# Gate scheduling in the hybrid block: early gate count, loading of the second-chunk operand, pooled-mix scratch and order of the first leftover gate units

A Trainium2 kernel in Tile, reviewed for correctness before it was run.

## The reference

~~~python
import jax, jax.numpy as jnp
from jax import lax
import numpy as np
D_MODEL = 1024
BATCH = 1
SEQ = 1024
DEPTH = 1
CHUNK = 64
POOL_GROUPS = 4
POOL_WINDOWS = (2, 4, 8, 16)
POOL_WIDTH = D_MODEL // 2
POOL_GROUP_DIM = POOL_WIDTH // POOL_GROUPS
SB_HEAD_DIM = 64
SB_HEADS = D_MODEL // 128
SB_WIDTH = SB_HEADS * SB_HEAD_DIM
SB_BLOCK = 128
MEM_LEN = 256
X_HEADS = 4
X_HEAD_DIM = D_MODEL // 16
X_WIDTH = X_HEADS * X_HEAD_DIM
N_BRANCHES = 3
D_FF = -(-8 * D_MODEL // (3 * 256)) * 256
RMS_EPS = 1e-6
IN_WIDTH = POOL_WIDTH + 3 * SB_WIDTH + X_WIDTH + N_BRANCHES * D_MODEL
kernel_name = "hybrid_pool_stickbreak_memx_block"
def rmsnorm(x, g):
    xf = x.astype(jnp.float32)
    y = xf * lax.rsqrt(jnp.mean(xf * xf, axis=-1, keepdims=True) + RMS_EPS) * g.astype(jnp.float32)
    return y.astype(x.dtype)
def pool_mixer(p, w_mix, scale):
    b, s, _ = p.shape
    pg = p.astype(jnp.float32).reshape(b, s, POOL_GROUPS, POOL_GROUP_DIM)
    c = jnp.concatenate([jnp.zeros((b, 1, POOL_GROUPS, POOL_GROUP_DIM), jnp.float32),
                         jnp.cumsum(pg, axis=1)], axis=1)
    windows = jnp.array(POOL_WINDOWS, jnp.int32)
    t1 = jnp.arange(1, s + 1, dtype=jnp.int32)[:, None]
    lo = jnp.maximum(t1 - windows[None, :], 0)
    g_idx = jnp.arange(POOL_GROUPS, dtype=jnp.int32)[None, :]
    c_lo = c[:, lo, g_idx]
    count = jnp.minimum(t1, windows[None, :]).astype(jnp.float32)
    mixed = (c[:, 1:] - c_lo) / count[None, :, :, None] - pg
    mixed = mixed.astype(p.dtype)
    y = jnp.einsum('bsgc,gcd->bsgd', mixed, w_mix)
    return y.reshape(b, s, POOL_WIDTH) * scale
def stick_breaking_attention(q, k, v):
    b, s, h, dh = q.shape
    nb = s // SB_BLOCK
    scale = 1.0 / float(np.sqrt(dh))
    kf = k.astype(jnp.float32).transpose(0, 2, 1, 3)
    vf = v.astype(jnp.float32).transpose(0, 2, 1, 3)
    qb = q.astype(jnp.float32).transpose(0, 2, 1, 3).reshape(b, h, nb, SB_BLOCK, dh)
    qb = qb.transpose(2, 0, 1, 3, 4)
    key_pos = jnp.arange(s, dtype=jnp.int32)[None, :]
    def one_block(args):
        q_blk, bi = args
        z = jnp.einsum('bhqd,bhkd->bhqk', q_blk, kf) * scale
        qpos = bi * SB_BLOCK + jnp.arange(SB_BLOCK, dtype=jnp.int32)[:, None]
        mask = key_pos < qpos
        log1m = jnp.where(mask, jax.nn.log_sigmoid(-z), 0.0)
        excl = lax.cumsum(log1m, axis=3, reverse=True) - log1m
        a = jnp.where(mask, jnp.exp(jax.nn.log_sigmoid(z) + excl), 0.0)
        return jnp.einsum('bhqk,bhkd->bhqd', a, vf)
    out = lax.map(one_block, (qb, jnp.arange(nb, dtype=jnp.int32)))
    out = out.transpose(1, 0, 3, 2, 4).reshape(b, s, h * dh)
    return out.astype(q.dtype)
def memory_cross_attention(q, mem_n, w_mem_kv):
    b, s = q.shape[:2]
    m = mem_n.shape[1]
    kv = (mem_n @ w_mem_kv).reshape(b, m, 2, X_HEADS, X_HEAD_DIM)
    mk, mv = kv[:, :, 0], kv[:, :, 1]
    scores = jnp.einsum('bshd,bmhd->bhsm', q.astype(jnp.float32), mk.astype(jnp.float32))
    p = jax.nn.softmax(scores / float(np.sqrt(X_HEAD_DIM)), axis=-1)
    out = jnp.einsum('bhsm,bmhd->bshd', p, mv.astype(jnp.float32))
    return out.reshape(b, s, X_WIDTH).astype(q.dtype)
def setup_inputs(seed: int = 0) -> dict:
    key = jax.random.key(seed)
    ks = jax.random.split(key, 20)
    f32 = jnp.float32
    def nrm(k, shape, fan_in):
        return jax.random.normal(k, shape, f32) * (fan_in ** -0.5)
    def gain(k, shape):
        return 1.0 + 0.02 * jax.random.normal(k, shape, f32)
    L = DEPTH
    return {
        "x": jax.random.normal(ks[0], (BATCH, SEQ, D_MODEL), f32),
        "mem": jax.random.normal(ks[1], (BATCH, MEM_LEN, D_MODEL), f32),
        "norm_mix_pre": gain(ks[2], (L, D_MODEL)),
        "w_in": nrm(ks[3], (L, D_MODEL, IN_WIDTH), D_MODEL),
        "w_pool_mix": nrm(ks[4], (L, POOL_GROUPS, POOL_GROUP_DIM, POOL_GROUP_DIM), POOL_GROUP_DIM),
        "pool_scale": gain(ks[5], (L, POOL_WIDTH)),
        "w_pool_o": nrm(ks[6], (L, POOL_WIDTH, D_MODEL), POOL_WIDTH),
        "w_sb_o": nrm(ks[7], (L, SB_WIDTH, D_MODEL), SB_WIDTH),
        "norm_mem": gain(ks[8], (L, D_MODEL)),
        "w_mem_kv": nrm(ks[9], (L, D_MODEL, 2 * X_WIDTH), D_MODEL),
        "w_x_o": nrm(ks[10], (L, X_WIDTH, D_MODEL), X_WIDTH),
        "w_out": nrm(ks[11], (L, D_MODEL, D_MODEL), D_MODEL),
        "norm_mix_post": gain(ks[12], (L, D_MODEL)),
        "norm_ffn_pre": gain(ks[13], (L, D_MODEL)),
        "w_ffn_in": nrm(ks[14], (L, D_MODEL, 2 * D_FF), D_MODEL),
        "w_ffn_out": nrm(ks[15], (L, D_FF, D_MODEL), D_FF),
        "norm_ffn_post": gain(ks[16], (L, D_MODEL)),
    }
def reference(x, mem, norm_mix_pre, w_in, w_pool_mix, pool_scale, w_pool_o, w_sb_o,
              norm_mem, w_mem_kv, w_x_o, w_out, norm_mix_post, norm_ffn_pre,
              w_ffn_in, w_ffn_out, norm_ffn_post):
    b, s, d = x.shape
    h = x
    for l in range(DEPTH):
        n = rmsnorm(h, norm_mix_pre[l])
        proj = n @ w_in[l]
        o0 = POOL_WIDTH
        o1 = o0 + 3 * SB_WIDTH
        o2 = o1 + X_WIDTH
        p_in = proj[..., :o0]
        qkv = proj[..., o0:o1].reshape(b, s, 3, SB_HEADS, SB_HEAD_DIM)
        xq = proj[..., o1:o2].reshape(b, s, X_HEADS, X_HEAD_DIM)
        gates = jax.nn.sigmoid(proj[..., o2:].astype(jnp.float32)).reshape(b, s, N_BRANCHES, d)
        y_pool = pool_mixer(p_in, w_pool_mix[l], pool_scale[l]) @ w_pool_o[l]
        y_sb = stick_breaking_attention(qkv[:, :, 0], qkv[:, :, 1], qkv[:, :, 2]) @ w_sb_o[l]
        mem_n = rmsnorm(mem, norm_mem[l])
        y_x = memory_cross_attention(xq, mem_n, w_mem_kv[l]) @ w_x_o[l]
        merged = (gates[:, :, 0] * y_pool.astype(jnp.float32)
                  + gates[:, :, 1] * y_sb.astype(jnp.float32)
                  + gates[:, :, 2] * y_x.astype(jnp.float32)).astype(h.dtype)
        h = h + rmsnorm(merged @ w_out[l], norm_mix_post[l])
        n2 = rmsnorm(h, norm_ffn_pre[l])
        gu = n2 @ w_ffn_in[l]
        ff = (jax.nn.silu(gu[..., :D_FF]) * gu[..., D_FF:]) @ w_ffn_out[l]
        h = h + rmsnorm(ff, norm_ffn_post[l])
    return h
_drawn_inputs = setup_inputs
def setup_inputs(seed=0):
    import zlib
    import numpy as np
    out = dict(_drawn_inputs(seed))
    spreads = {}
    factors = {'norm_mix_pre': 2.971,
     'pool_scale': 11.564,
     'norm_mem': 8.0,
     'norm_mix_post': 3.515,
     'norm_ffn_pre': 3.311,
     'norm_ffn_post': 17.547}
    for name, (base, spread) in spreads.items():
        noise = np.random.default_rng([zlib.crc32(name.encode()), seed]).standard_normal(out[name].shape)
        drawn = base * np.exp(spread * noise) if base else spread * noise
        out[name] = __import__('jax').numpy.asarray(drawn.astype(out[name].dtype))
    for name, factor in factors.items():
        out[name] = (out[name] * factor).astype(out[name].dtype)
    return out
~~~

## The kernel before

This version passed the check below.

Parts that the change does not touch are left out, as marked.

~~~python
from contextlib import ExitStack
import concourse.bass as bass
import concourse.tile as tile
from concourse import mybir
from concourse.masks import make_identity
from concourse._compat import with_exitstack
F32 = mybir.dt.float32
F32R = mybir.dt.float32r
AF = mybir.ActivationFunctionType
ALU = mybir.AluOpType
PSUM = bass.MemoryType.PSUM
P = 128
D = 1024
KT = D // P
S = 1024
C = 512
NC = S // C
MEM = 256
NH = 8
HD = 64
XH = 4
DFF = 2816
NFF = DFF // P
EPS = 1e-6
SCALE = 0.125
LEAD = 8
HOLD = 3
EARLY = 3
PAIRED = 6
FILL_FIRST = 4
FILL_LAST = 8
TB = C // P
G_PRE, G_MEM, G_FPRE, G_POOL = 0, 8, 16, 24
@with_exitstack
def hybrid_block(
    ctx: ExitStack,
    tc: tile.TileContext,
    x: bass.AP,
    x_rows: bass.AP,
    mem: bass.AP,
    gains: bass.AP,
    post: bass.AP,
    w_pool: bass.AP,
    w_pool_l: bass.AP,
    w_q: bass.AP,
    w_k: bass.AP,
    w_v: bass.AP,
    w_xq: bass.AP,
    w_gate: bass.AP,
    w_mix: bass.AP,
    w_pool_o: bass.AP,
    w_sb_o: bass.AP,
    w_mk: bass.AP,
    w_mv: bass.AP,
    w_x_o: bass.AP,
    w_out: bass.AP,
    w_ffn_in: bass.AP,
    w_ffn_out: bass.AP,
    out: bass.AP,
):
    nc = tc.nc
    const = ctx.enter_context(tc.tile_pool(name="const", bufs=1))
    act = ctx.enter_context(tc.tile_pool(name="act", bufs=32))
    wpool = ctx.enter_context(tc.tile_pool(name="w", bufs=6))
    ap_ = ctx.enter_context(tc.tile_pool(name="a", bufs=16))
    b1p = ctx.enter_context(tc.tile_pool(name="b1", bufs=8))
    b2p = ctx.enter_context(tc.tile_pool(name="b2", bufs=8))
    cp = ctx.enter_context(tc.tile_pool(name="c", bufs=12))
    dp = ctx.enter_context(tc.tile_pool(name="d", bufs=6))
    rp = ctx.enter_context(tc.tile_pool(name="r", bufs=4))
    small = ctx.enter_context(tc.tile_pool(name="small", bufs=3))
    dram = ctx.enter_context(tc.tile_pool(name="dram", bufs=1, space=bass.MemoryType.DRAM))
    pa = ctx.enter_context(tc.tile_pool(name="pa", bufs=3, space=PSUM))
    pz = ctx.enter_context(tc.tile_pool(name="pz", bufs=2, space=PSUM))
    pt = ctx.enter_context(tc.tile_pool(name="pt", bufs=2, space=PSUM))
    pv = ctx.enter_context(tc.tile_pool(name="pv", bufs=1, space=PSUM))
    def t_act():
        return act.tile([P, C], F32R, tag="act", name="act")
    def t_a(dt=F32):
        return ap_.tile([P, C], dt, tag="a", name="a")
    def t_b1(dt=F32):
        return b1p.tile([P, C], dt, tag="b1", name="b1")
    def t_b2(dt=F32):
        return b2p.tile([P, C], dt, tag="b2", name="b2")
    def t_c(dt=F32):
        return cp.tile([P, C + 16], dt, tag="c", name="c")
    def t_d(dt=F32):
        return dp.tile([P, C + 16], dt, tag="d", name="d")
    def t_g():
        return small.tile([P, C], F32, tag="g", name="g", bufs=2)
    def t_r(dt=F32):
        return rp.tile([P, C + 16], dt, tag="r", name="r")
    def load(dst, src, queue=nc.sync):
        if dst.dtype == F32R and queue is not nc.gpsimd:
            dst, src = dst.bitcast(F32), src.bitcast(F32)
        tc.keep_in_program_order(queue.dma_start(dst, src))
    def ps_a():
        return pa.tile([P, C], F32, tag="pa", name="pa")
    def ps_z():
        return pz.tile([P, C], F32, tag="pz", name="pz")
    def ps_t():
        return pt.tile([P, C], F32, tag="pt", name="pt")
    def ps_v():
        return pv.tile([P, C], F32, tag="pv", name="pv")
    g_sb = const.tile([P, 28], F32, name="g_sb")
    nc.gpsimd.dma_start(g_sb, gains)
    ident = const.tile([P, P], F32, name="ident")
    make_identity(nc, ident)
    ones = const.tile([P, P], F32, name="ones")
    nc.vector.memset(ones, 1.0)
    mhalf = const.tile([P, 4], F32, name="mhalf")
    nc.vector.memset(mhalf, -0.5)
    zero = const.tile([P, 1], F32, name="zero")
    nc.vector.memset(zero, 0.0)
    warm = const.tile([P, 1], F32, name="warm")
# ... lines 116 to 119 left out
    rcnt = const.tile([P, 16], F32, name="rcnt")
# ... lines 121 to 124 left out
    def split(src, n=C, lo=nc.vector, into=None):
        ws = wpool.tile([P, C], F32, tag="ws", name="ws", bufs=3)
        load(ws[:, :n], src)
        if into is None:
            wh = wpool.tile([P, C], F32R, tag="wh", name="wh", bufs=5)
            wl = wpool.tile([P, C], F32R, tag="wl", name="wl", bufs=5)
# ... lines 131 to 143 left out
    def inv_root(v, n):
        r = small.tile([P, 4], F32, tag="rc", name="rc")
        nc.gpsimd.tensor_tensor(r[:, :n], v[:, :n], mhalf[:, :n], ALU.pow)
        return r
    def rms_rows(ssum, width, pc, dst):
# ... lines 149 to 153 left out
        v = small.tile([P, 4], F32, tag="rv", name="rv")
        nc.vector.tensor_scalar(v[:, :nb], pc[:, :nb], 1.0 / D, EPS, ALU.mult, ALU.add)
        r = inv_root(v, nb)
        diag = t_r()
        for b in range(nb):
            nc.vector.tensor_scalar(
# ... lines 160 to 166 left out
    xgl = [[None] * NC for _ in range(KT)]
    ssum = [t_r()[:, :C] for _ in range(NC)]
    pp = [[ps_a(), ps_a()], [ps_a(), ps_z()], [ps_z(), ps_v()], [None, None]]
    w_units = [None] * KT
# ... lines 171 to 177 left out
    for k in range(KT):
        for c in range(NC):
            if c == 0:
                xr = act.tile([P, C], F32, tag="act", name="act")
                xs.append(xr)
            else:
                xr = t_d()[:, :C]
            load(xr, x[k, c])
            if c == 0:
                w_units[k] = split(w_pool[k], 3 * P)
            nc.scalar.activation(xgh[k][c], xr, AF.Copy, scale=gain(G_PRE, k))
            xgl[k][c] = (t_b1 if k < 4 else t_b2)(F32R)
            nc.vector.scalar_tensor_tensor(
                xgl[k][c], xr, gain(G_PRE, k), xgh[k][c].bitcast(F32), ALU.mult, ALU.subtract
# ... lines 192 to 200 left out
    HK = KT // 2
    A = {n: [None] * HK for n in ("11", "12", "21", "22", "S1", "S2", "S3", "S4")}
    def parts(src, hi, lo, eng=nc.vector):
        nc.scalar.copy(hi, src)
        eng.tensor_sub(lo, src, hi.bitcast(F32))
        return hi, lo
    def normed_x(k, c, t, kept=False):
        if not kept:
            load(t, x[k, c])
        nc.vector.scalar_tensor_tensor(t, t, gain(G_PRE, k), rbc[c], ALU.mult, ALU.mult)
# ... lines 211 to 216 left out
    for q in range(4):
        h, l = t_act(), t_act()
        for i in range(2):
            k, s = 2 * q + i, slice(i * MEM, (i + 1) * MEM)
# ... lines 221 to 230 left out
    for c in range(NC):
        rb = t_r()[:, :C]
        rms_rows(ssum[c], C, pc[:, c * TB : (c + 1) * TB], rb)
        rbc.append(rb)
        pool_step(4 + c)
        if c == 1:
            first_mk = [split(w_mk[0, half]) for half in range(2)]
            first_gate = [t_g(), t_g()]
            for half in range(2):
                load(first_gate[half], w_gate[KT, half])
        else:
            for q in range(HK):
                A["11"][q] = parts(normed_x(q, 0, xs[q], True), t_act(), t_act())
    for q in range(4):
        sq = t_c()[:, :C]
# ... lines 246 to 253 left out
    for q in range(HK):
        A["12"][q] = parts(normed_x(q + HK, 0, xs[q + HK], True), t_act(), t_act())
    raw_d = [
        [dram.tile([P, C], F32, name=f"raw{g}{c}") for c in range(NC)] for g in range(4)
# ... lines 258 to 291 left out
    def split_v(ps, n_heads, dst, scale=None):
        v = dst.rearrange("p (a b d) -> p a b d", b=4, d=HD)[:, : n_heads // 2]
        pv_ = ps[:, : n_heads * HD].rearrange("p (a b d) -> p a b d", b=2, d=HD)
        if scale is None:
            nc.scalar.copy(v[:, :, 0:4:3, :], pv_)
            nc.vector.tensor_sub(v[:, :, 1:3, :], pv_, v[:, :, 0:4:3, :].bitcast(F32))
# ... lines 298 to 304 left out
    def add_halves(ps, n, e, dst):
        own, other = (slice(0, HD), slice(HD, P)) if e == 0 else (slice(HD, P), slice(0, HD))
        t = small.tile([P, MEM], F32, tag="t", name="t", bufs=2)
# ... lines 308 to 311 left out
    for p in range(2):
# ... lines 313 to 320 left out
        mk = small.tile([P, MEM], F32, tag="t", name="t", bufs=2)
# ... lines 322 to 330 left out
                bs = slice(b * P, (b + 1) * P)
                mm3(
                    pmv[b][:, :MEM], mnh[k][:, bs], mnl[k][:, bs], wh[:, s], wl[:, s],
                    k == 0, k == KT - 1,
                )
    for b in range(2):
        split_v(pmv[b], XH, mv[b], rm[:, b : b + 1])
    def w_parts(u, lo=nc.vector):
        wh = wpool.tile([P, C], F32R, tag="wh", name="wh", bufs=5)
        wl = wpool.tile([P, C], F32R, tag="wl", name="wl", bufs=5)
        return parts(u, wh, wl, lo)
    def product(ps, w, a, first=False):
        wh, wl = w
        for q in range(HK):
            qs = slice(q * P, (q + 1) * P)
            ah, al = A[a][q]
            mm3(ps, wh[:, qs], wl[:, qs], ah, al, first and q == 0, q == HK - 1, not first)
    def copied(ps):
        t = t_c()[:, :C]
        nc.scalar.copy(t, ps)
        return t
    def aside():
        if background:
            background.pop(0)()
    background = []
    def quarters(src, m):
        raw = [[None, None], [None, None]]
        for h, i in ((0, 0), (1, 0), (0, 1), (1, 1)):
            raw[h][i] = t_b2()
            load(raw[h][i], src[m + i, h])
        return raw
    def opening(raw, sink, other=ps_a):
        (b11, b12), (b21, b22) = raw
        X, Y = ps_a(), other()
        product(X, w_parts(b11), "11", True)
        p1 = copied(X)
        product(Y, w_parts(b21), "12", True)
        nc.vector.tensor_add(p1, Y, p1)
        sink(0, 0, p1)
        return X
    def pairs(jobs, raws=None):
        raws = raws or [jobs[0][0]()]
        ahead = len(raws)
        opened = [opening(raws[j], jobs[j][1], (ps_a, ps_z)[j]) for j in range(ahead)]
        for j, (_, sink) in enumerate(jobs):
            (b11, b12), (b21, b22) = raws[j]
            if len(raws) == j + 1 < len(jobs):
                raws.append(jobs[j + 1][0]())
            X, Y = opened[j], ps_a()
            t = b11
            nc.vector.tensor_sub(t, b12, t)
            product(Y, w_parts(t), "S1", True)
            s5 = copied(Y)
            aside()
            nc.vector.tensor_sub(t, b22, t)
            product(X, w_parts(t), "S2")
            s2 = copied(X)
            product(Y, w_parts(b22), "S4")
            nc.vector.tensor_add(s2, Y, s2)
            sink(0, 1, s2)
            aside()
            nc.vector.tensor_sub(b12, b22, b12)
            product(X, w_parts(b12), "S3")
            nc.vector.tensor_add(s5, X, s5)
            sink(1, 1, s5)
            nc.vector.tensor_sub(b21, b21, t)
            if len(opened) == j + 1 < len(jobs):
                opened.append(opening(raws[j + 1], jobs[j + 1][1]))
            product(X, w_parts(b21), "22")
            sink(1, 0, X)
            aside()
    gated = [
        [[dram.tile([P, C], F32, name=f"gt{b}{m}{c}") for c in range(NC)] for m in range(KT)]
        for b in range(3)
    ]
    def to_gate(b, m):
        def sink(c, i, t):
            u = t_g() if c == 1 and i == 0 else t
            nc.scalar.activation(u, t, AF.Sigmoid)
            nc.gpsimd.dma_start(gated[b][m + i][c], u)
        return sink
    gate_accs = {}
    def gate_step(t, half, c, w):
        wh, wl = w
        if half == 0:
            gate_accs[t, c] = ps_a()
        for q in range(HK):
            qs = slice(q * P, (q + 1) * P)
            ah, al = A[("1", "2")[c] + ("1", "2")[half]][q]
            mm3(
                gate_accs[t, c], wh[:, qs], wl[:, qs], ah, al,
                half == 0 and q == 0, half == 1 and q == HK - 1,
            )
        if half == 1:
            gt = t_g()
            nc.scalar.activation(gt, gate_accs.pop((t, c)), AF.Sigmoid)
            nc.gpsimd.dma_start(gated[t // KT][t % KT][c], gt)
    def early(m):
        for half in range(2):
            w = w_parts(first_gate[half]) if m == 0 else split(w_gate[KT + m, half])
            gate_step(KT + m, half, 0, w)
    early(0)
    sums, a22 = [None] * HK, [None] * HK
    for q in range(HK):
        room = t_d if q < 3 else t_r
        sums[q], a22[q] = normed_x(q, 1, room()[:, :C]), normed_x(q + HK, 1, room()[:, :C])
        nc.vector.tensor_add(sums[q], sums[q], a22[q])
        A["S1"][q] = parts(sums[q], t_act(), t_act())
    xq_raws = [quarters(w_xq, 0)]
    early(1)
    xq_raws.append(quarters(w_q, 0))
    early(2)
    for q in range(HK):
        nc.vector.tensor_sub(sums[q], sums[q], xs[q])
        A["S2"][q] = parts(sums[q], t_a(F32R), t_a(F32R))
    for q in range(HK):
        u = xs[q + HK]
        nc.vector.tensor_sub(u, u, sums[q])
        A["S4"][q] = parts(u, t_a(F32R), t_a(F32R))
    for q in range(HK):
        nc.vector.tensor_sub(sums[q], a22[q], sums[q])
        A["S3"][q] = parts(sums[q], t_b1(F32R), t_b1(F32R))
    for q in range(HK):
        A["22"][q] = parts(a22[q], t_act(), t_act())
    def part_tiles(name, n):
        return [
            [[dram.tile([P, C], F32R, name=f"{name}{p}{c}{i}") for i in range(2)] for c in range(NC)]
            for p in range(n)
        ]
    xq_d, q_d, k_d = part_tiles("xq", 2), part_tiles("q", 4), part_tiles("k", 4)
    def to_parts(dst, m):
        def sink(c, i, t):
            hi, lo = parts(t, t_d(F32R)[:, :C], t_d(F32R)[:, :C])
            for u, d in zip((hi, lo), dst[m + i][c]):
                nc.gpsimd.dma_start(d, u)
        return sink
    def stacked(dst, src, e):
        r = slice(e * HD, (e + 1) * HD)
        load(dst[:HD], src[e][r])
        load(dst[HD:], src[1 - e][r])
    def twice(dst, src, e):
        for half in (slice(0, HD), slice(HD, P)):
            load(dst[half], src[e * HD : (e + 1) * HD])
    xo_d = [
        [[dram.tile([P, C], F32R, name=f"xo{p}{c}{i}") for i in range(2)] for c in range(NC)]
        for p in range(2)
    ]
    def scores(h, t2):
        if t2 == 0:
            xq[h] = [t_r(F32R)[:, :C] for _ in range(NC)]
            for c in range(NC):
                stacked(xq[h][c], xq_d[h // 2][c], h % 2)
        ms = slice(h % 2 * MEM, (h % 2 + 1) * MEM)
        z, ew = ps_z(), t_c()[:, :C]
        st = small.tile([P, 8], F32, tag="st", name="st")
# ... lines 486 to 503 left out
    def recalled(h, ew, dst):
        ptr = ps_t()
        for i in range(2):
            for b in range(2):
# ... lines 508 to 511 left out
                )
        ah, al = t_d(F32R)[:, :C], t_d(F32R)[:, :C]
        split_ps(ah, al, ptr)
        po = ps_v()
# ... lines 516 to 525 left out
    def recall(n):
        def step():
# ... lines 528 to 530 left out
            if n % 8 == 0:
                xo[:] = [t_g() for _ in range(NC)]
            if n + 1 < len(units):
                ready[n + 1] = scores(*units[n + 1])
            recalled(h, ready.pop(n), xo[t2 // 2][:, (t2 % 2) * MEM : (t2 % 2 + 1) * MEM])
            if n % 8 == 7:
                for c in range(NC):
                    oh, ol = parts(xo[c], t_d(F32R)[:, :C], t_d(F32R)[:, :C])
                    nc.gpsimd.dma_start(xo_d[h // 2][c][0], oh)
                    nc.gpsimd.dma_start(xo_d[h // 2][c][1], ol)
        return step
    ph = [[None] * NC for _ in range(4)]
    pl = [[None] * NC for _ in range(4)]
    ph_d = part_tiles("ph", 4)
    def pooled(g, c):
        def step():
            win = 2 << g
            p_in = t_c()
            load(p_in[:, :C], raw_d[g][c])
            if c == 1:
                nc.vector.memset(p_in[:, C:], 0.0)
            else:
                load(p_in[:, C:], raw_d[g][1][:, :16])
                nc.vector.tensor_mul(p_in[:, C:], p_in[:, C:], rbc[1][:, :16])
            nc.vector.tensor_mul(p_in[:, :C], p_in[:, :C], rbc[c])
            s = p_in
            step_, width = 1, C + 16
            while step_ < win:
                width -= step_
                nxt = t_c()
                nc.vector.tensor_add(nxt[:, :width], s[:, :width], s[:, step_ : step_ + width])
                s = nxt
                step_ *= 2
            e = slice(C - win + 1, C)
            if c == 1:
                fix = small.tile([P, 16], F32, tag="fix", name="fix")
                nc.vector.tensor_mul(fix[:, : win - 1], s[:, e], rcnt[:, 17 - win :])
            mixed = s[:, :C]
            nc.vector.scalar_tensor_tensor(
                mixed, mixed, 1.0 / win, p_in[:, :C], ALU.mult, ALU.subtract
            )
            if c == 1:
                nc.vector.tensor_sub(mixed[:, e], fix[:, : win - 1], p_in[:, e])
            mh, ml = parts(mixed, t_d(F32R)[:, :C], t_d(F32R)[:, :C])
            pm = ps_v()
            gs = slice(g * P, (g + 1) * P)
            mm3(pm, mix_h[:, gs], mix_l[:, gs], mh, ml, True, True)
            hi, lo = t_d(F32R)[:, :C], t_d(F32R)[:, :C]
            nc.scalar.activation(hi, pm, AF.Copy, scale=gain(G_POOL, g))
            nc.vector.scalar_tensor_tensor(
                lo, pm, gain(G_POOL, g), hi.bitcast(F32), ALU.mult, ALU.subtract
            )
            for t, d in zip((hi, lo), ph_d[g][c]):
                nc.gpsimd.dma_start(d, t)
        return step
    heads = {}
    def fetch(p, c):
        if c == 0:
            heads[p] = [[[None] * NC for _ in range(2)] for _ in range(3)]
        qst, kh, kl = heads[p]
        for e in range(2):
            for tiles in (qst, kh, kl):
                tiles[e][c] = t_c(F32R)[:, :C]
            stacked(qst[e][c], q_d[p][c], e)
            twice(kl[e][c], k_d[p][c][1], e)
            twice(kh[e][c], k_d[p][c][0], e)
        if p % 2 == 0 and c == 1:
            for j in range(KT - 1, -1, -1):
                v = v_sb[j][p // 2] = t_a(F32R)
                load(v, v_d[j][p // 2])
    mix_h, mix_l = split(w_mix)
    v_sb = [[None, None] for _ in range(KT)]
    v_d = [
        [dram.tile([P, C], F32R, name=f"v{j}{h}") for h in range(2)] for j in range(KT)
    ]
    def second_q():
        background.extend(recall(n) for n in range(len(units)))
        background.extend(pooled(g, c) for g in range(4) for c in (1, 0))
        background.append(lambda: fetch(0, 0))
        return quarters(w_q, 2)
    pairs(
        [
            (None, to_parts(xq_d, 0)),
            (None, to_parts(q_d, 0)),
# ... lines 615 to 617 left out
    )
    pairs([(lambda m=m: quarters(w_k, m), to_parts(k_d, m)) for m in (0, 2)])
    W = C // 2
    raw = [[[None, None], [None, None]], [[None, None], [None, None]]]
    for h, i in ((0, 0), (1, 0), (0, 1), (1, 1)):
        for j in range(2):
            raw[h][i][j] = t_b2()
            for q in range(2):
                load(
# ... lines 627 to 629 left out
    def v_product(banks, ws, a, first=False):
        for b in range(TB):
            ps = banks[b // 2][:, (b % 2) * W : (b % 2 + 1) * W]
            bs = slice(b * P, (b + 1) * P)
            for k in range(HK):
# ... lines 635 to 637 left out
                mm3(
                    ps, ah[:, bs], al[:, bs], wh[:, qs], wl[:, qs],
                    first and k == 0 and b % 2 == 0, k == HK - 1, not first or b % 2 == 1,
                )
    def two(us):
        return [w_parts(u) for u in us]
    def to_values(c, i, ts):
        for b in range(TB):
            t = t_d(F32R)[:, :C]
            split_v(ts[b // 2][:, (b % 2) * W : (b % 2 + 1) * W], 4, t)
            nc.gpsimd.dma_start(v_d[c * TB + b][i], t)
    def sub2(dst, x_, y_):
        for j in range(2):
            nc.vector.tensor_sub(dst[j], x_[j], y_[j])
    (b11, b12), (b21, b22) = raw
    X, Y = [ps_a(), ps_a()], [ps_a(), ps_z()]
    v_product(Y, two(b21), "12", True)
    p2 = [copied(t) for t in Y]
    aside()
    v_product(X, two(b11), "11", True)
    for i in range(2):
        nc.vector.tensor_add(p2[i], X[i], p2[i])
    to_values(0, 0, p2)
    aside()
    sub2(b11, b12, b11)
    v_product(Y, two(b11), "S1", True)
    s5 = [copied(t) for t in Y]
    aside()
    sub2(b11, b22, b11)
    v_product(X, two(b11), "S2")
    s2 = [copied(t) for t in X]
    aside()
    v_product(Y, two(b22), "S4")
    for i in range(2):
        nc.vector.tensor_add(s2[i], Y[i], s2[i])
    to_values(0, 1, s2)
    aside()
    sub2(b12, b22, b12)
    v_product(X, two(b12), "S3")
    for i in range(2):
        nc.vector.tensor_add(s5[i], X[i], s5[i])
    to_values(1, 1, s5)
    aside()
    sub2(b21, b21, b11)
    v_product(X, two(b21), "22")
    to_values(1, 0, X)
    pairs([(lambda m=m: quarters(w_gate, m), to_gate(0, m)) for m in range(0, PAIRED, 2)])
    while background:
        aside()
    for q in range(HK):
        u = normed_x(q, 1, t_d()[:, :C])
        A["21"][q] = parts(u, t_act(), t_act())
    later = [
        (b * KT + m, half, c)
        for b in range(3)
        for m in range(PAIRED if b == 0 else 0, KT)
        for half in range(2)
        for c in range(1 if b == 1 and m < EARLY else 0, NC)
    ]
    gate_units = list(dict.fromkeys((t, half) for t, half, _ in later))
    gate_w = {}
    def gate_load():
        if gate_units:
            t, half = gate_units.pop(0)
            ws = wpool.tile([P, C], F32, tag="ws", name="ws", bufs=3)
            load(ws, w_gate[t, half])
            gate_w[t, half] = ws
    def fill(n):
        for _ in range(n):
            t, half, c = later.pop(0)
            if gate_w[t, half].__class__ is not tuple:
                gate_w[t, half] = w_parts(gate_w[t, half])
                gate_load()
            gate_step(t, half, c, gate_w[t, half])
    for _ in range(3):
        gate_load()
    def sticks(qst, kh, kl, t2, e):
        att = {}
        carry = {}
        for c in range(t2 // 2, NC):
            rows = {}
            for i in (2 * t2, 2 * t2 + 1):
                qb = qst[e][i // 4][:, (i % 4) * P : (i % 4 + 1) * P]
                lo = (i % 4) * P if c == i // 4 else 0
                z = ps_z()
                nc.tensor.matmul(z[:, lo:], qb, kl[e][c][:, lo:], start=True, stop=False)
                nc.tensor.matmul(z[:, lo:], qb, kh[e][c][:, lo:], start=False, stop=True)
                sg, rest = t_b2(), t_a()
                nc.scalar.activation(rest[:, lo:], z[:, lo:], AF.Sigmoid, scale=-SCALE)
                nc.scalar.activation(sg[:, lo:], z[:, lo:], AF.Sigmoid, scale=SCALE)
                if c == i // 4:
                    for t, at, fill in ((rest, lo, 1.0), (sg, lo, 0.0)):
                        nc.gpsimd.affine_select(
                            t[:, at : at + P], t[:, at : at + P], [[1, P]], ALU.is_gt, fill,
                            base=0, channel_multiplier=-1,
                        )
                rows[i] = lo, sg, rest
            for i, (lo, sg, rest) in rows.items():
                ex = t_r()
                start = 1.0 if c == i // 4 else carry[i][:, C : C + 1]
                if c == i // 4:
# ... lines 739 to 750 left out
    def values(t2, e, h, att, dst):
        po = ps_v()
        for j2 in range(t2, 4):
# ... lines 754 to 756 left out
            for j in (2 * j2 + 1, 2 * j2):
                rows = [i for i in (2 * t2, 2 * t2 + 1) if j >= i]
                for n, i in enumerate(rows):
# ... lines 760 to 763 left out
                    )
                blocks.append((j, col, len(rows) * P))
                col += len(rows) * P
            ah, al = t_d(F32R), t_d(F32R)
            split_ps(ah[:, :col], al[:, :col], ptr[:, :col])
            for n, (j, at, wd) in enumerate(blocks):
                vs = v_sb[j][h // 4][:, (h % 4) * P : (h % 4 + 1) * P]
                last = j2 == 3 and n == 1
                nc.tensor.matmul(
                    po[:, :wd], vs, al[:, at : at + wd], start=j2 == t2 and n == 0, stop=False
                )
                nc.tensor.matmul(po[:, :wd], vs, ah[:, at : at + wd], start=False, stop=last)
        add_halves(po, MEM, e, dst)
    fill(FILL_FIRST)
    inside = len(later) - FILL_LAST
    done = filled = 0
    share = [15, 11, 7, 3]
# ... lines 781 to 783 left out
    def stick_unit(p, t2, e):
        if (t2, e) == (0, 0):
            fetch(p, 1)
        if (t2, e) == (2, 0) and p < 3:
            fetch(p + 1, 0)
        return sticks(*heads[p], t2, e)
    ahead = stick_unit(*units[0])
    for n, (p, t2, e) in enumerate(units):
        att = ahead
        if n + 1 < len(units):
            ahead = stick_unit(*units[n + 1])
        if e == 0 and t2 == 0:
            for c in range(NC):
                o_sb[p][c] = t_b1()
# ... lines 798 to 808 left out
    merge_w = []
    fill(len(later))
    for c in range(NC):
        for g in range(4):
# ... lines 813 to 819 left out
    for c in range(NC):
        for p in range(4):
            oh[p][c] = t_c(F32R)[:, :C]
            ol[p][c] = t_c(F32R)[:, :C] if c == 0 else t_b2(F32R)
            nc.scalar.copy(oh[p][c], o_sb[p][c])
            nc.vector.tensor_sub(ol[p][c], o_sb[p][c], oh[p][c].bitcast(F32))
# ... lines 826 to 834 left out
    for m in range(KT):
        if m + 1 < KT:
            w_merge(m + 1)
        else:
            early = [split(w_out[0, k], lo=nc.gpsimd) for k in range(2)]
        (xwh, xwl), (wh, wl), (pwh, pwl) = merge_w[m]
        for c in range(NC):
# ... lines 842 to 850 left out
            for q in range(2):
                qs = slice(q * 256 + (m % 2) * P, q * 256 + (m % 2 + 1) * P)
                xh, xl = xo[2 * c + q]
                mm3(px, xwh[:, qs], xwl[:, qs], xh, xl, q == 0, q == 1)
            gt = [t_d()[:, :C] for _ in range(3)]
            for b in range(3):
                load(gt[b], gated[b][m][c])
# ... lines 858 to 861 left out
            nc.vector.tensor_add(gt[1], gt[1], gt[2])
            mgh[m][c], mgl[m][c] = t_act(), t_act()
            nc.scalar.copy(mgh[m][c], gt[1])
            nc.vector.tensor_sub(mgl[m][c], gt[1], mgh[m][c].bitcast(F32))
# ... lines 866 to 868 left out
    hid_d = [[dram.tile([P, C], F32, name=f"hid{t}{h}") for h in range(2)] for t in range(KT)]
# ... lines 870 to 872 left out
    for c in range(NC):
        st = small.tile([P, 8], F32, tag="st1", name="st1")
        for h in range(2):
            ps = [ps_a(), ps_a(), ps_a(), ps_v()] if h == 0 else [ps_z(), ps_z(), ps_t(), ps_t()]
            for k in range(KT):
                wh, wl = early[k] if c == h == 0 and k < 2 else split(w_out[h, k], lo=nc.gpsimd)
                if c == 0 and k == 4:
                    g_post[0][h] = t_r()[:, :C]
                    load(g_post[0][h], post[0:1, h * C : (h + 1) * C].broadcast_to([P, C]))
                for b in range(TB):
                    bs = slice(b * P, (b + 1) * P)
                    mm3(ps[b], mgh[k][c][:, bs], mgl[k][c][:, bs], wh, wl, k == 0, k == KT - 1)
            for b in range(TB):
                t = hid[c * TB + b][h] = t_a()
                nc.vector.tensor_mul(t, ps[b], g_post[0][h])
                sq = t_d()[:, :C]
                nc.scalar.activation(
                    sq, ps[b], AF.Square, scale=1.0 / 32, accum_out=st[:, h * TB + b : h * TB + b + 1]
                )
        v = small.tile([P, 4], F32, tag="rv", name="rv")
        mean_squares(st, v, TB)
        r = inv_root(v, TB)
        st = small.tile([P, 8], F32, tag="st1", name="st1")
        for b in range(TB):
            for h in range(2):
# ... lines 898 to 900 left out
                nc.vector.scalar_tensor_tensor(t, t, r[:, b : b + 1], xr, ALU.mult, ALU.add)
                sq = t_d()[:, :C]
                nc.scalar.activation(
                    sq, t, AF.Square, scale=1.0 / 32, accum_out=st[:, h * TB + b : h * TB + b + 1]
                )
                nc.gpsimd.dma_start(hid_d[c * TB + b][h], t)
        v = small.tile([P, 4], F32, tag="rv", name="rv")
# ... lines 908 to 910 left out
        for b in range(TB):
            for h in range(2):
                hn[b][h] = t_b2()
                nc.vector.tensor_scalar(
                    hn[b][h], hid[c * TB + b][h], r[:, b : b + 1], None, ALU.mult
# ... lines 916 to 925 left out
        if c == 0:
            for k in range(KT):
                raw1[k] = normed(k, t_b1 if k < HK else t_c)
                A["11" if k < HK else "12"][k % HK] = parts(raw1[k], t_act(), t_act())
    def b_half(j, half, up=0, tile_=t_b2):
        u = tile_()
        load(u, w_ffn_in[2 * j + up, half])
        return u
    def opening(j, hold=True, lo=nc.vector):
        X = ps_a() if hold else ps_z()
        Z = ps_z() if j < LEAD else ps_t()
# ... lines 937 to 944 left out
        d = [dram.tile([P, C], F32, name=f"open{j}_{i}") for i in range(2)]
# ... lines 946 to 951 left out
    with tc.high_priority():
        for q in range(HK):
            s[q], a22[q] = normed(q, t_a), normed(q + HK, t_d)
            nc.vector.tensor_add(s[q], s[q], a22[q])
            A["S1"][q] = parts(s[q], t_act(), t_act())
        for q in range(HK):
            nc.vector.tensor_sub(s[q], s[q], raw1[q])
            A["S2"][q] = parts(s[q], t_act(), t_act())
        for q in range(HK):
            u = raw1[q + HK]
            nc.vector.tensor_sub(u, u, s[q])
            A["S4"][q] = parts(u, t_a(F32R), t_a(F32R))
        for q in range(HK):
            nc.vector.tensor_sub(s[q], a22[q], s[q])
            A["S3"][q] = parts(s[q], t_b1(F32R), t_b1(F32R))
        for q in range(HK):
            A["22"][q] = parts(a22[q], t_a(F32R), t_a(F32R))
    HF = NFF // 2
    ff_d = {
        n: [dram.tile([P, C], F32, name=f"ff{n}_{k}") for k in range(HF)]
# ... lines 972 to 982 left out
    for j in range(NFF):
        (b11, b12), (b21, b22) = raw
        X, g1 = opened[j]
        if X is None:
            d = g1
            p1, g1 = t_c()[:, :C], t_c()[:, :C]
            load(p1, d[0])
            load(g1, d[1])
        held = X is not None
        if not held:
            X = ps_a()
# ... lines 994 to 1000 left out
        Y = ps_z()
        t = wpool.tile([P, C], F32, tag="ws", name="ws", bufs=3)
# ... lines 1003 to 1005 left out
        nc.vector.tensor_sub(t, b22, t)
        product(X, w_parts(t), "S2", not held)
        s2 = copied(X) if held else added(X, p1)
        product(Y, w_parts(b22), "S4")
# ... lines 1010 to 1015 left out
        nc.vector.tensor_sub(b21, b21, t)
        if j + 1 < NFF and j + 1 >= LEAD:
            opened.append(opening(j + 1))
        product(X, w_parts(b21), "22")
        g2 = t_d()[:, :C]
        if held:
            nc.scalar.activation(g2, X, AF.Silu)
# ... lines 1023 to 1030 left out
        else:
            keep("12", k, f1)
            keep("22", k, f2)
            u3 = t_d()[:, :C]
            nc.vector.tensor_sub(u3, u1, u2)
            keep("S3", k, u3)
# ... lines 1037 to 1039 left out
            keep("S2", k, u1)
            u4 = t_d()[:, :C]
            nc.vector.tensor_sub(u4, f1, u1)
            keep("S4", k, u4)
    X = [ps_a(), ps_a(), ps_a(), ps_v()]
    Y = [ps_z(), ps_z(), ps_t(), ps_t()]
    slots = [t_a] * 12 + [lambda: act.tile([P, C], F32, tag="act", name="act")] * 32
    wu = {}
    def w_raw(i, h, k):
        if (i, h, k) not in wu:
            u = slots.pop()()
            load(u, w_ffn_out[i * HF + k, h])
            wu[i, h, k] = u
        return wu[i, h, k]
    T = [None] * HF
# ... lines 1055 to 1075 left out
    def a_of(n, k):
        u = t_b2()
        load(u, ff_d[n][k])
        return parts(u, t_d(F32R)[:, :C], t_d(F32R)[:, :C])
    def out_product(banks, a, b, first=False):
        for k in range(HF):
            ah, al = a_of(a, k)
            wh, wl = w_parts(b_of(b, k))
            for i in range(TB):
                bs = slice(i * P, (i + 1) * P)
                mm3(banks[i], ah[:, bs], al[:, bs], wh, wl, first and k == 0, k == HF - 1, not first)
    def add_bank(t, ps):
        nc.vector.tensor_add(t, ps, t)
# ... lines 1089 to 1103 left out
    for h in range(2):
        g_post[1][h] = t_r()[:, :C]
        load(g_post[1][h], post[1:2, h * C : (h + 1) * C].broadcast_to([P, C]))
    def residual(t):
        res = [t_b2(), t_b2()]
        for h in range(2):
            load(res[h], hid_d[t][h])
        return res
    def finish(t, first_ps, res):
        st = small.tile([P, 8], F32, tag="st1", name="st1")
        for h in (1, 0):
            src = first_ps if h == 0 and first_ps is not None else y[t][h]
            sq = t_d()[:, :C]
            nc.scalar.activation(sq, src, AF.Square, scale=1.0 / 32, accum_out=st[:, h : h + 1])
            if src is not y[t][h]:
                y[t][h] = t_c()[:, :C]
            nc.vector.tensor_mul(y[t][h], src, g_post[1][h])
        v = small.tile([P, 4], F32, tag="rv", name="rv")
# ... lines 1122 to 1131 left out
    for k in range(HF):
        u = t_b2()
        load(u, ff_d["22"][k])
        room = [t_act() if k < 8 else t_a(F32R) for _ in range(4)]
        last.append((parts(u, *room[:2]), parts(b_of("T4", k), *room[2:])))
        if k < TB:
            finish(k, None, residual(k))
# ... lines 1139 to 1148 left out
_INS = [
    "x", "x_rows", "mem", "gains", "post", "w_pool", "w_pool_l", "w_q", "w_k", "w_v", "w_xq", "w_gate", "w_mix", "w_pool_o",
    "w_sb_o", "w_mk", "w_mv", "w_x_o", "w_out", "w_ffn_in", "w_ffn_out",
]
def kernel(**inputs):
# ... lines 1154 to 1169 left out
    arrays = {
# ... lines 1171 to 1186 left out
        "w_xq": columns(w_in[:, o1:o2]),
        "w_gate": columns(w_in[:, o2:]),
        "w_mix": a["w_pool_mix"][0].transpose(1, 0, 2).reshape(P, C),
        "w_pool_o": rows(a["w_pool_o"][0], 1),
# ... lines 1191 to 1200 left out
    for name in _INS:
        v = np.ascontiguousarray(arrays[name])
        feeds[f"in_{name}_dram"] = v
        args.append(
            nc.dram_tensor(
# ... lines 1206 to 1208 left out
    args.append(nc.dram_tensor("out_0_dram", (KT, P, D), F32, kind="ExternalOutput").ap())
# ... lines 1210 to 1215 left out
~~~

## The change

The change moves gate work to where TensorE would otherwise wait. One more first-chunk gate row is computed before the Strassen operands are ready. The operand `A["21"]` is fetched and normalised beside the last gate pair instead of after it.
The pooled branch keeps its split pair in the `r` pool, which relieves the `d` pool. The first four leftover gate units run chunk 0 before chunk 1, so they start on operands that already exist.

~~~diff
--- before.py
+++ after.py
@@ -24,9 +24,9 @@
 EPS = 1e-6
 SCALE = 0.125
 LEAD = 8
 HOLD = 3
-EARLY = 3
+EARLY = 4
 PAIRED = 6
 FILL_FIRST = 4
 FILL_LAST = 8
 TB = C // P
@@ -367,16 +367,18 @@
         product(Y, w_parts(b21), "12", True)
         nc.vector.tensor_add(p1, Y, p1)
         sink(0, 0, p1)
         return X
-    def pairs(jobs, raws=None):
+    def pairs(jobs, raws=None, beside_last=None):
         raws = raws or [jobs[0][0]()]
         ahead = len(raws)
         opened = [opening(raws[j], jobs[j][1], (ps_a, ps_z)[j]) for j in range(ahead)]
         for j, (_, sink) in enumerate(jobs):
             (b11, b12), (b21, b22) = raws[j]
-            if len(raws) == j + 1 < len(jobs):
+            if len(raws) == j + 1 and j + 1 < len(jobs):
                 raws.append(jobs[j + 1][0]())
+            elif beside_last is not None:
+                beside_last()
             X, Y = opened[j], ps_a()
             t = b11
             nc.vector.tensor_sub(t, b12, t)
             product(Y, w_parts(t), "S1", True)
@@ -439,8 +441,9 @@
     xq_raws = [quarters(w_xq, 0)]
     early(1)
     xq_raws.append(quarters(w_q, 0))
     early(2)
+    early(3)
     for q in range(HK):
         nc.vector.tensor_sub(sums[q], sums[q], xs[q])
         A["S2"][q] = parts(sums[q], t_a(F32R), t_a(F32R))
     for q in range(HK):
@@ -570,9 +573,9 @@
                 mixed, mixed, 1.0 / win, p_in[:, :C], ALU.mult, ALU.subtract
             )
             if c == 1:
                 nc.vector.tensor_sub(mixed[:, e], fix[:, : win - 1], p_in[:, e])
-            mh, ml = parts(mixed, t_d(F32R)[:, :C], t_d(F32R)[:, :C])
+            mh, ml = parts(mixed, t_r(F32R)[:, :C], t_r(F32R)[:, :C])
             pm = ps_v()
             gs = slice(g * P, (g + 1) * P)
             mm3(pm, mix_h[:, gs], mix_l[:, gs], mh, ml, True, True)
             hi, lo = t_d(F32R)[:, :C], t_d(F32R)[:, :C]
@@ -680,21 +683,25 @@
     aside()
     sub2(b21, b21, b11)
     v_product(X, two(b21), "22")
     to_values(1, 0, X)
-    pairs([(lambda m=m: quarters(w_gate, m), to_gate(0, m)) for m in range(0, PAIRED, 2)])
+    a21 = []
+    pairs(
+        [(lambda m=m: quarters(w_gate, m), to_gate(0, m)) for m in range(0, PAIRED, 2)],
+        beside_last=lambda: a21.extend(normed_x(q, 1, t_b2()) for q in range(HK)),
+    )
+    for q in range(HK):
+        A["21"][q] = parts(a21[q], t_act(), t_act())
     while background:
         aside()
-    for q in range(HK):
-        u = normed_x(q, 1, t_d()[:, :C])
-        A["21"][q] = parts(u, t_act(), t_act())
     later = [
         (b * KT + m, half, c)
         for b in range(3)
         for m in range(PAIRED if b == 0 else 0, KT)
         for half in range(2)
         for c in range(1 if b == 1 and m < EARLY else 0, NC)
     ]
+    later[:2 * NC] = sorted(later[: 2 * NC], key=lambda n: (n[2], n[1]))
     gate_units = list(dict.fromkeys((t, half) for t, half, _ in later))
     gate_w = {}
     def gate_load():
         if gate_units:
~~~

## The check

The check is the build for the chip, then a run in the instruction-level simulator with its race detector on. The run must end, and the outputs must be finite and agree with the reference within bounds. The ways it can end:

A. it passes
B. a data race: two accesses to the same memory (SBUF, PSUM or DRAM) that nothing orders, a PSUM bank conflict among them
C. a semaphore race: a wait that different increments can meet, or an increment or clear that is not ordered with a wait and can change what the wait sees
D. deadlock or hang: instructions wait on each other for ever, whether the build finds the cycle, the simulator stops, or the run times out
E. NaN or inf turns up in an output or on the way
F. wrong values: finite, but they differ from the reference by more than the check allows
G. a read of memory that was never written or still holds another tile's data, or an access out of bounds
H. the build refuses the kernel: no space, an operand or instruction that the hardware rules do not allow, or a check of the builder such as low-precision accumulation
I. the chip stops the program with an error

## The review, before the run

The greatest risk is slot starvation: a tile needing a slot whose holder is last used later in the code. Tile supplies the semaphores, and tiles of one tag take slots in code order. It is therefore enough that code order itself never runs out of slots.

**`b2`, 8 slots (`beside_last`).** `raws` starts with one entry, so jobs 0 and 1 append and only job 2 reaches `elif beside_last is not None`. The callback runs exactly once.
- At that point `raws[2]` holds four slots. `raws[1]` was last read by `product(X, w_parts(b21), "22")` at the end of job 1, so its four slots are free.
- `a21` takes those four, making 8 of 8. Nothing else claims `b2` until `parts(a21[q], ...)`; `fetch`, `pooled` and `to_gate` use other tags.
- The next user is `sg` in `sticks`, after the release.

**`act`, 32 slots.** "11", "12", "S1" and "22" hold 8 each. `A["21"]` needs 8 more. "S1" is last read inside the final `pairs` job, and the splits come after `pairs` returns. `gate_step` reads only "11", "12", "21" and "22".

**`r`, 4 slots (`pooled`).** This place deserves the least trust. `rbc[0]` and `rbc[1]` stay live through pooling, leaving two slots.
- `xq[h]` uses those two during recall. The score reads end in `recall(14)`, which issues `scores(*units[15])` for 16 units (4 heads by 4 quarters). Every `pooled` step is queued after every recall.
- `sums[3]` and `a22[3]` also sat there, but their last reads precede the pairs.
- Each `pooled` step takes two slots for `mh, ml` and frees them at its `mm3`. The count is 2 + 2 = 4, with no spare. No other `r` tile can be live across this range, because `xq` beside `rbc` already filled the pool in the passing version.

**Background order.** The queue holds 16 recalls, 8 pooled steps and 1 fetch, 25 in all.
- `second_q` fills it in job 1 of the first `pairs`. The asides are 6 there, 6 in the k pairs, 6 in the v section and 9 in the gate pairs, 27 in total.
- Pooling ends in gate job 1, and `fetch(0, 0)` runs at the first aside of job 2. The `while background` loop is already empty, so moving the "21" splits ahead of it changes nothing.
- No aside was added. The two `g` slots that `xo` holds therefore still never meet `to_gate`'s `t_g()`.

**`early(3)`.** It reads "11" and "12", which are complete and stay live. It uses one `pa` bank, one `g` tile, and the usual `ws`/`wh`/`wl` rotation of 3/5/5. It writes `gated[1][3][0]`. The `m < EARLY` filter drops exactly that tile from `later`, so each gate tile is written once.

**Sorted units.** The first four entries are all t = 6. They become (6,0,0), (6,1,0), (6,0,1), (6,1,1).
- `gate_units` keeps its order, so the three preloaded `ws` tiles match.
- Two weight splits stay live out of five, and `FILL_FIRST = 4` consumes them together.
- Each accumulator still opens at half 0 and closes at half 1. The PSUM page of the Trainium skill warns against two groups opening in one bank; every `ps_a` tile has its own bank.

**Fill budget.** `later` shrinks from 66 to 64 and `inside` from 54 to 52. A fill boundary may split a gate, leaving at most two of three `pa` banks open. `fill(len(later))` drains the rest.

**Load order.** Sync loads stay in program order. The `x` loads into `a21` wait only on earlier work, so they cannot block what would free them.

**Data, shapes, numerics.** `normed_x(q, 1, ...)` still reads chunk 1 and `rbc[1]` for q < 4, which is what c = 1, half = 0 needs. The `b2` tile is `[P, C]` F32, the same as the `t_d()[:, :C]` slice it replaces. The `t_r(F32R)[:, :C]` tiles are written in full by `parts` before `mm3` reads them. The arithmetic is unchanged.

**Races.** Every new tile is tracked by Tile, and DRAM tiles keep one writer before their readers.

Chances: A 93%, B 1%, C 0.5%, D 3%, E 0.5%, F 1%, G 0.5%, H 0.4%, I 0.1%.
Forecast: A.

## The result

The version passed the check.

## An earlier try

An earlier version of this change produced NaN or inf:

~~~text
NonfiniteError: gt130_917 has 65536 nan elements, 100%
~~~

From that version to this one:

~~~diff
--- before.py
+++ after.py
@@ -436,18 +436,19 @@
     for q in range(HK):
         room = t_d if q < 3 else t_r
         sums[q], a22[q] = normed_x(q, 1, room()[:, :C]), normed_x(q + HK, 1, room()[:, :C])
         nc.vector.tensor_add(sums[q], sums[q], a22[q])
         A["S1"][q] = parts(sums[q], t_act(), t_act())
     xq_raws = [quarters(w_xq, 0)]
     early(1)
     xq_raws.append(quarters(w_q, 0))
     early(2)
+    early(3)
     for q in range(HK):
         nc.vector.tensor_sub(sums[q], sums[q], xs[q])
         A["S2"][q] = parts(sums[q], t_a(F32R), t_a(F32R))
     for q in range(HK):
         u = xs[q + HK]
         nc.vector.tensor_sub(u, u, sums[q])
         A["S4"][q] = parts(u, t_a(F32R), t_a(F32R))
     for q in range(HK):
         nc.vector.tensor_sub(sums[q], a22[q], sums[q])
~~~

## Which parts matter

Each of these was run through the same check:

- the change without its part at lines 28 to 28 (from `EARLY = 3`) of the kernel before: passed the check
- the change without its part at lines 377 to 379 (from `if len(raws) == j + 1 < len(jobs):`) of the kernel before: was refused by the build ("IndexError: list index out of range /   line 1216, in kernel: hybrid_block(tc, *args) /   line 691, in hybrid_block: A["21"][q] = parts(a21[q], t_act(), t_act())")

## Why

**Early gate rows: what the filter skips must be written by a caller.** `early(m)` runs `gate_step(KT + m, half, 0, w)`, which ends in `nc.gpsimd.dma_start(gated[t // KT][t % KT][c], gt)`. For m = 3, t is 11, so it writes `gated[1][3][0]`, the tile named `gt130`. The filter `for c in range(1 if b == 1 and m < EARLY else 0, NC)` removes that same tile from `later`. The merge reads it with `load(gt[b], gated[b][m][c])`.

The earlier try had `EARLY = 4` without `early(3)`. Nothing wrote the tile, and the tool reported "gt130_917 has 65536 nan elements, 100%", which is all 128 × 512 elements. Adding the call was the only difference, so this cause is settled.

The coupling is one-sided. Without the change to `EARLY = 3`, both `early(3)` and `later` produce `gt130`, and the kernel still passed. Both compute the same value, `gate_accs.pop((t, c))` has closed the first accumulator, and Tile orders the two writes. At least one write is needed; exactly one is only cheaper.

**`beside_last` fires once.** The gate call passes no `raws`, so the list starts at one entry. Jobs 0 and 1 append; in job 2 `len(raws) == j + 1 and j + 1 < len(jobs)` is false and the callback runs. With the part around that test left out, the build stopped at `A["21"][q] = parts(a21[q], t_act(), t_act())` with an IndexError, because `a21` stayed empty. That shows the dependence on the call, not the slot arithmetic. A caller passing both two preloaded `raws` and `beside_last` would take the `elif` in job 0 as well (not run).

**`b2`, 8 slots.** At the callback, job 2's quarters hold four. Job 1's four are last read at or before `product(X, w_parts(b21), "22")`, earlier in code order, so `a21` fits. Called before job 1's last reads, with job 2's quarters already loaded, `a21` would need slots whose release stands later in code (not run).

**`act`, 32 slots.** "11", "12", "S1" and "22" hold all 32. The "21" splits come after `pairs` returns, when "S1" has had its last read. Splitting inside the callback would stand before job 2's `product(Y, w_parts(t), "S1", True)` and find no free slot (not run).

**`r`, 4 slots.** `rbc` holds two and each pooled step takes two for `mh, ml`, released by `mm3(pm, mix_h[:, gs], mix_l[:, gs], mh, ml, True, True)`. The head tiles `xq[h]` use the same two slots, but `background.extend` queues all recalls before the pooled steps. Interleaving the two could ask for six (not run).

**Sorted units.** The first four entries all have t = 6 and become (half 0, c 0), (half 1, c 0), (half 0, c 1), (half 1, c 1). Half 0 still opens each accumulator and half 1 closes it, and `gate_units` keeps its order. Two of five weight splits are live.

**Not settled.** No run leaves out the move to `t_r`, the sort or the move of the splits alone. Their safety rests on the pass of the whole and on the counts. The number of recall units and the rest of the first `pairs` job list stand in lines left out above.

## On a chip

The pass does not show that TensorE idles less on a chip, which appears to be the purpose of the reordering. "TensorE: Matmul & The Clock Gate" of the Trainium skill says that idle gaps beyond about 3.4 µs can halve the array clock again, and no timing is shown here.

## The review in hindsight

The forecast was right. The deciding step was tying the new call to the filter: "It writes `gated[1][3][0]`" and "The `m < EARLY` filter drops exactly that tile from `later`". The earlier try failed on precisely that tile when the call was missing.

"So each gate tile is written once" is true, but stronger than needed: the run with `EARLY` left at 3 wrote the tile twice and passed. The review also traced `beside_last` job by job and found that it fires exactly once. The run with that part left out shows that it must fire at least once: without the call, `a21` is empty.

It gave the least trust to the `r` pool. No run tests that part alone, so the choice is neither confirmed nor refuted. The counts of 16 recall units and 6 asides in the first `pairs` were inferred from usage, since their definitions are not printed in full, and could have been marked so.

## What to carry to other kernels

When a constant makes a later loop skip work that an earlier call is meant to have done, list every skipped output and find its write. A skipped output without a write came back all NaN in the simulator, while a duplicate write of the same value, ordered by Tile, passed. When a hook fills a list for later code, count on which trips its branch is taken: here the build failed on the empty list once the hook was not called.
